# A change to a kernel

A Trainium2 kernel in raw Bass. Each change is traced through the code before it is run; then its result is given, and at the end why.

## The inputs

From the reference program:

~~~python
D_MODEL = 1024
BATCH = 1
SEQ = 256
DEPTH = 1
N_META = 16
BLOCK = 128
PAD_FRONT = BLOCK - N_META
HEAD_DIM = 64
FOX_HEADS = 8
SWA_Q_HEADS = 8
SWA_KV_HEADS = 2
WINDOW = 128
N_BUCKETS = 32
MAX_DISTANCE = 128
D_FF = 2816
EPS = 1e-6
NEG = -1e30
FORGET_BIAS_INIT = 2.0
FOX_W = FOX_HEADS * HEAD_DIM
SWA_QW = SWA_Q_HEADS * HEAD_DIM
SWA_KVW = SWA_KV_HEADS * HEAD_DIM
D_IN = 3 * FOX_W + FOX_HEADS + SWA_QW + 2 * SWA_KVW + 2 * D_MODEL
CHUNK = 64
CONV_CH = D_MODEL // 2
CONV_WIDTH = 31
RET_HEADS = 8
RET_DV = (D_MODEL // 2) // RET_HEADS
RET_DK = RET_DV // 2
D_MIX = CONV_CH + RET_HEADS * RET_DV
N_MEM = 256
XATTN_HEADS = 4
XATTN_HEAD_DIM = D_MODEL // XATTN_HEADS
D_FF_2 = 4 * D_MODEL
ROPE_BASE = 10000.0
IN_SPLITS = (CONV_CH, CONV_CH, RET_HEADS * RET_DK, RET_HEADS * RET_DK, RET_HEADS * RET_DV, RET_HEADS * RET_DV)
D_IN_2 = sum(IN_SPLITS)
_drawn_inputs = setup_inputs
def setup_inputs(seed=0):
    out = dict(first_inputs(seed))
    for name, value in second_inputs(seed + 1).items():
        if name != "x":
            out[name + "_2"] = value
    return out
def setup_inputs(seed=0):
    import zlib
    import numpy as np
    out = dict(_drawn_inputs(seed))
    spreads = {}
    factors = {'forget_bias': 2.85,
     'swa_q_norm': 4.727,
     'swa_k_norm': 5.326,
     'swa_sinks': 8.0,
     'norm_mix_w_2': 3.348,
     'conv_b_2': 3.731,
     'conv_ln_w_2': 6.958,
     'conv_ln_b_2': 7.993,
     'ret_gn_w_2': 8.0,
     'norm_xattn_w_2': 8.0,
     'norm_mem_w_2': 8.0,
     'norm_mlp_w_2': 12.037}
    for name, (base, spread) in spreads.items():
        noise = np.random.default_rng([zlib.crc32(name.encode()), seed]).standard_normal(out[name].shape)
        drawn = base * np.exp(spread * noise) if base else spread * noise
        out[name] = __import__('jax').numpy.asarray(drawn.astype(out[name].dtype))
    for name, factor in factors.items():
        out[name] = (out[name] * factor).astype(out[name].dtype)
    return out
~~~

## The kernel

This version passes the check below. Parts that the changes do not touch are left out, as marked.

~~~python
from contextlib import ExitStack
import numpy as np
import concourse.bass as bass
from concourse import mybir
F32 = mybir.dt.float32
F32R = mybir.dt.float32r
I32 = mybir.dt.int32
ALU = mybir.AluOpType
ACT = mybir.ActivationFunctionType
AX = mybir.AxisListType
P = 128
D = 1024
KT = D // P
HALF = KT // 2
NX = 256
META = 16
T = NX + META
SEG = P + META
W2 = 2 * SEG
FF = 2816
FT = FF // P
FF2 = 4096
F2T = FF2 // P
HEADS = 8
HD = 64
EPS = 1e-6
NEG = -1e30
WINDOW = 128
BUCKETS = 32
CONV = 512
TAPS = 31
XH_DIM = 256
# ... lines 33 to 45 left out
]
V_FOXQ, V_FOXK, V_SWAQ, V_SWAK, V_FBIAS, V_FREQ, V_CONVB, V_LNW, V_LNB, V_GNW, V_SINK = (
    0, 1, 2, 3, 4, 5, 6, 10, 14, 18, 22)
# ... lines 49 to 54 stand in the diff
    first, sizes, banks = {}, [], []
    for name, n, tiles, groups, ring in PHASES:
        first[name] = (len(sizes), len(banks))
        sizes += [tiles] * n
        banks += [(len(banks) + i) % ring for i in range(groups)]
    need = [max([p + 1 for p in range(g) if banks[p] == b], default=0) for g, b in enumerate(banks)]
    return first, sizes, banks, need
def build(nc, io):
# ... lines 63 to 67 left out
        at = c if like is None else like
        assert at not in plain
        return c + 1 - (len(plain) if at > plain[0] else 0)
    ctx = ExitStack()
    with ctx:
        def sem(name):
            return ctx.enter_context(nc.semaphore(name))
        top = [((nc.sbuf_base + 63) // 64) * 64]
        def place(name, shape, dt=F32, at=None):
            size = int(np.prod(shape[1:])) * 4
            size = (size + 31) // 32 * 32
            where = top[0] if at is None else at[0]
            t = nc.alloc_sbuf_tensor_at(name, shape, dt, offset=where)
            if at is None:
                top[0] += size
            else:
                at[0] += size
                assert at[0] <= nc.sbuf_usable_end, (name, at[0])
            return t
# ... lines 87 to 89 left out
        x2 = place("x2", [P, KT, 2, W2], F32R)
        res = place("res", [P, KT, W2])
        ones = place("ones", [P, P])
# ... lines 93 to 98 stand in the diff
        epsc = place("epsc", [P, 2])
        rstd = place("rstd", [P, W2])
        root = place("root", [P, 4])
        inv = place("inv", [P, 4])
        sqsum = place("sqsum", [P, W2])
        work_at = top[0]
        sq = place("sq", [P, 2, W2])
# ... lines 106 to 114 stand in the diff
        hid2 = place("hid2", [P, 2 * F2T * NX], F32R, at)
        at = [area]
# ... lines 117 to 121 left out
        vm = place("vm", [HD + META, 640], F32, at)
# ... lines 123 to 125 left out
        rel = place("rel", [P, HEADS, SEG + T], F32, at)
        att = place("att", [P, 2, 3 * SEG], F32, at)
# ... lines 128 to 138 stand in the diff
        fexp = place("fexp", [HEADS, T], F32, at)
        fmin = place("fmin", [HEADS, T], F32, at)
# ... lines 141 to 144 left out
        onehot = place("onehot", [BUCKETS + 1, REL_X + REL_M], F32, at)
        relrow = place("relrow", [HEADS, REL_X + REL_M], F32, at)
        vt = place("vt", [P, 2, T], F32, at)
        assert at[0] <= gate_at + 16 * NX * 4
        at = [area]
# ... lines 150 to 171 left out
        decay = place("decay", [P, HEADS, 384], F32, at)
        at = [glu_at]
        qx = place("qx", [P, KT, NX], F32, at)
        at = [v2_at]
        vmem = place("vmem", [P, 2, D], F32, at)
        at = [decay_at]
# ... lines 178 to 180 left out
        at = [area + 2 * F2T * NX * 4]
# ... lines 182 to 185 left out
        at = [area]
        outb = place("outb", [P, KT, NX], F32, at)
        ps = [ctx.enter_context(nc.psum_tensor(f"bank{i}", [P, 512], F32)) for i in range(8)]
# ... lines 189 to 207 left out
        const_in, pos_in = sem("const_in"), sem("pos_in")
        ones_set, mask_set = sem("ones_set"), sem("mask_set")
        angle_step = sem("angle_step")
# ... lines 211 to 219 stand in the diff
        table_set, rel_const, rel_mm, rel_row, rel_out, rel_in = (
            sem(s) for s in ("table_set", "rel_const", "rel_mm", "rel_row", "rel_out", "rel_in"))
# ... lines 222 to 243 left out
        def seg(ap):
            return ap.rearrange("p (s t) -> p s t", s=2)[:, :, 0:P]
# ... lines 246 to 255 left out
        def hid(low, j, n):
            count = FT if n == T else F2T
# ... lines 258 to 260 left out
        def bodies(eng, n, per, body):
            count = n // per
# ... lines 263 to 271 left out
        def split_hi(act, c0, per, i, j):
# ... lines 273 to 277 left out
            tiles = sizes[c] if static else sizes[c0 + per + j]
# ... lines 279 to 281 left out
            nc.scalar.activation(whi[:, s, 0:tiles * P], raw[:, s, 0:tiles * P], ACT.Copy).then_inc(w_hi, 1)
        def split_lo(dve, c0, per, i, j):
# ... lines 284 to 288 left out
            tiles = sizes[c] if static else sizes[c0 + per + j]
# ... lines 290 to 299 left out
        def strip(out, s, tiles, rhs, start=True, stop=True, at=0, before=None, begin=0, end=None):
# ... lines 301 to 314 left out
        def token_sums(out, src, toks, cols, start, stop):
            n = cols.shape[-1]
            for b, tok in enumerate(toks):
                mm = nc.tensor.matmul(out[:, b * n:(b + 1) * n], src[:, tok:tok + P], cols, start=start and b == 0,
                                      stop=stop and b == len(toks) - 1)
            return mm
# ... lines 321 to 324 left out
        def blocks(width):
            return (0, P, SEG) if width == T else (0, P)
        one_col = ones[:, 0:1]
        head_cols = same[:, :].rearrange("p (h d) -> p h d", h=2)[:, :, 0]
# ... lines 329 to 332 left out
        def pe_stat(pe, n, full):
# ... lines 334 to 336 left out
            token_sums(STAT, sqsum, blocks(T if full else NX), one_col, True, True).then_inc(stat_mm, 1)
        def pe_norm(pe, n, full):
# ... lines 339 to 341 left out
            spread(STAT[:, P:], inv, blocks(T if full else NX)).then_inc(norm_bc, 1)
# ... lines 343 to 353 left out
        def act_x(n, m, full):
            nc.scalar.activation(x_tile(0, m, full), res_tile(m, full), ACT.Copy, scale=gain(n, m)).then_inc(x_hi, 1)
        def act_square(n, m, full, par):
            opens = isinstance(m, int) and m == (0 if n else HALF)
            dst = sqsum if opens else sq[:, par, :]
            nc.scalar.activation(flat_or_two(dst, full), res_tile(m, full), ACT.Square).then_inc(sq_ready, 1)
        def dve_square(dve, n, m, full, par):
            if isinstance(m, int) and m == 0:
                return
            width = T if full else NX
# ... lines 364 to 371 left out
        def act_norm(act, n, full):
            width = T if full else NX
            nb = len(blocks(width))
            act.wait_ge(stat_mm, n + 1)
            nc.scalar.activation(root[:, 0:nb], STAT[:, 0:nb], ACT.Sqrt, bias=epsc[:, 0:1],
                                 scale=1.0 / D).then_inc(norm_sd, 1)
# ... lines 378 to 402 left out
        def pe_ff_in(pe, name, n, width):
            c0, g0 = first[name]
            rhs = x_rhs("all" if width == T else "packed")
            def body(i, edge):
                for j in range(4):
# ... lines 408 to 413 left out
                    strip(out[:, 0:width], (c0 + j) % RING, KT, rhs, before=before).then_inc(pe_done, 1)
# ... lines 415 to 419 left out
        def act_ff_in(act, name, n, width):
            c0, g0 = first[name]
            f = ffs[name[:2]]
            def body(i, edge):
                for j in range(4):
# ... lines 425 to 428 left out
                    if j % 2 == 0:
                        act.wait_ge(acc_free, g0 + 4 * i + j + 1)
                        nc.scalar.activation(sg[:, 0:width], tg[:, 0:width], ACT.Silu).then_inc(f["silu"], 1)
                    else:
                        act.wait_ge(f["prod"], u + 1)
                        nc.scalar.activation(hid(0, u, width), hd[:, 0:width], ACT.Copy).then_inc(f["hhi"], 1)
            bodies(act, counts[name], 4, body)
        def dve_ff_in(dve, name, n, width):
# ... lines 437 to 442 left out
            def body(i, edge):
                for j in range(4):
# ... lines 445 to 451 left out
                    if j % 2 == 0:
                        nc.vector.tensor_tensor(tg[:, 0:width], out, rstd[:, 0:width], ALU.mult).then_inc(acc_free, 1)
                        if not head:
                            hidden_lo(u - 1)
                    else:
                        nc.vector.tensor_tensor(tu[:, 0:width], out, rstd[:, 0:width], ALU.mult).then_inc(acc_free, 1)
# ... lines 458 to 466 left out
        def pe_residual(pe, name, cpm, width, rhs, ready, late=0):
            c0, g0 = first[name]
            tiles = sizes[c0]
# ... lines 470 to 475 left out
            def head():
# ... lines 477 to 481 left out
                for j in range(2):
                    one(outs[j], j, begin=tiles - late, before=None if j else ready).then_inc(pe_done, 1)
            def body(i, edge):
# ... lines 485 to 487 left out
                for j in range(2 if opening and late else 0, per):
# ... lines 489 to 492 left out
                    wait = (lambda t: ready(q * tiles + t)) if opening and m == 0 else None
# ... lines 494 to 507 left out
        def dve_residual(dve, name, n, full, cpm, scale, prep=True):
            c0, g0 = first[name]
            width = T if full else NX
            per = 2 * cpm if cpm > 1 else 4
            mpb = per // cpm
            def body(i, edge):
                for j in range(per):
                    if j % cpm == cpm - 1:
# ... lines 516 to 519 left out
                        if full:
                            nc.vector.scalar_tensor_tensor(res_tile(k, full), flat_or_two(out, full), scale,
                                                           res_tile(k, full), ALU.mult, ALU.add).then_inc(acc_free, 1)
                        else:
                            nc.vector.scalar_tensor_tensor(res_tile(k, full), two(out[:, 0:NX]), scale,
                                                           res_tile(k, full), ALU.mult, ALU.add).then_inc(res_half, 1)
                            dve.wait_ge(res_half, k + (halves[name] + 1))
                            nc.vector.scalar_tensor_tensor(res_tile(k, full), two(out[:, NX:2 * NX]), scale,
                                                           res_tile(k, full), ALU.mult, ALU.add).then_inc(acc_free, 1)
# ... lines 529 to 540 left out
        QKT = 13
        V_FIRST, GATES = 14, 19
        PAIRS = 8
        STEP0 = 18
        def qk_tile(t):
            if t < 4:
                return kn[:, t, :], T, V_FOXK
            if t < 8:
                return qn[:, t - 4, :], NX, V_FOXQ
# ... lines 550 to 555 stand in the diff
            return p if p < 4 else 4
        def pe_mix_chunk(pe, q):
            pe.wait_ge(w_lo, splits(mc + q))
            out = start_group(pe, mg, 1, q, 0)
            wide = q < 5 or q == 9 or V_FIRST <= q < GATES
            rhs = x_rhs("all" if wide else "x")
            strip(out[:, 0:T if wide else NX], (mc + q) % RING, KT, rhs,
# ... lines 563 to 580 left out
        def pe_mix_extra(pe, q):
            if q == 0:
# ... lines 583 to 602 stand in the diff
                pe.wait_ge(norm_r, N_MIX + 1)
                nc.tensor.matmul(ps[4][0:HEADS, 0:REL_X], table[:, :], onehot[:, 0:REL_X], start=True, stop=True)
                nc.tensor.matmul(ps[5][0:HEADS, 0:REL_M], table[:, :], onehot[:, REL_X:], start=True,
                                 stop=True).then_inc(rel_mm, 1)
            if q == 8:
                pe.wait_ge(f_dve, 6)
                pe.wait_ge(rel_row, 2)
                for tt, tok in enumerate((0, SEG)):
                    mm = nc.tensor.matmul(ps[5][:, tt * HEADS:(tt + 1) * HEADS], cum[:, tok:tok + P],
                                          ident[0:HEADS, 0:HEADS], start=True, stop=True)
                mm.then_inc(cq_mm, 1)
# ... lines 614 to 621 stand in the diff
                    mm = nc.tensor.transpose(v_bank(t)[:, b * P:(b + 1) * P], vt[:, t % 2, tok:tok + P], ident[:, :])
                mm.then_inc(v_tr, 1)
# ... lines 624 to 633 stand in the diff
                    mm = nc.tensor.matmul(ps[4 + half][:, lo:lo + n], qn[b:b + HD, p, tok:tok + P],
                                          kn[b:b + HD, kt, 0:n], start=True, stop=True)
            mm.then_inc(at_s, 1)
# ... lines 637 to 643 stand in the diff
                    nc.tensor.transpose(bank[:, n * P:(n + 1) * P], att[:, half, lo:lo + P], ident[:, :])
                nc.tensor.transpose(bank[:, 3 * P:4 * P], attm[:, half, :], ident[:, :]).then_inc(at_tr, 1)
        def pe_values(pe, p):
            col = p * P if p < 4 else 512
            pe.wait_ge(at_pt, 2 * p + 2)
            if p == 0:
                pe.wait_ge(v_copied, 4 * (GATES - V_FIRST))
            else:
                pe.wait_ge(o_lo, p)
            halves = [(b, slice(col + b, col + b + HD)) for b in (0, HD)]
# ... lines 654 to 684 left out
        def act_turned(act, p):
            for half, bank in enumerate(turn_banks):
                act.wait_ge(at_tr, 2 * p + half + 1)
                if p:
                    act.wait_ge(at_pv, p)
                nc.scalar.activation(pts[:, half, :], bank[:, :], ACT.Copy).then_inc(at_pt, 1)
# ... lines 691 to 696 stand in the diff
                                     bias=vecs[0:HEADS, V_FBIAS:V_FBIAS + 1]).then_inc(f_act, 1)
                act.wait_ge(f_act, 1)
                nc.scalar.activation(fexp[:, :], fabs[:, :], ACT.Exp, scale=-1.0).then_inc(f_act, 1)
                act.wait_ge(f_act, 2)
                nc.scalar.activation(flog[:, :], fexp[:, :], ACT.Ln, bias=ones[0:HEADS, 0:1]).then_inc(f_act, 1)
            if 3 <= q < 3 + QKT:
                t = q - 3
                dst, width, _ = qk_tile(t)
                act.wait_ge(acc_free, mg + t + 2)
# ... lines 706 to 721 stand in the diff
                nc.scalar.activation(relrow[:, REL_X:], ps[5][0:HEADS, 0:REL_M], ACT.Copy).then_inc(rel_row, 1)
            if V_FIRST + 2 <= q <= GATES + 1:
                t = q - 2 - V_FIRST
                col = slice(t * P, (t + 1) * P)
                act.wait_ge(v_tr, t + 1)
                nc.scalar.activation(v0[:, col], v_bank(t)[:, 0:P], ACT.Copy).then_inc(v_copied, 1)
                for b, at_col in ((0, P), (HD, 3 * P)):
                    nc.scalar.activation(vm[b:b + META, t * P + b:t * P + b + HD],
                                         v_bank(t)[b:b + META, at_col + b:at_col + b + HD], ACT.Copy).then_inc(v_copied, 1)
                nc.scalar.activation(v1[:, col], v_bank(t)[:, 2 * P:3 * P], ACT.Copy).then_inc(v_copied, 1)
        def act_softmax(act, u):
            half = u % 2
# ... lines 734 to 740 left out
            if u >= 8:
                h = head(u)
                nc.scalar.activation(small[:, 12 + 2 * half:14 + 2 * half], neg, ACT.Exp,
                                     bias=vecs[:, V_SINK + h:V_SINK + h + 1]).then_inc(at_exp, 1)
# ... lines 745 to 748 left out
        def act_heads_out(act, t):
            act.wait_ge(at_pv, t + 1)
            nc.scalar.activation(oy2[:, t, 0, :], ps[7][:, 0:NX], ACT.Copy).then_inc(o_hi, 1)
        def dve_mix(dve):
            dve.wait_ge(angle_step, ANGLE_STEPS)
            dve.wait_ge(vec_in, 16)
            for q in range(STEP0):
# ... lines 756 to 777 stand in the diff
                if q == 2:
                    dve_forget_scan(dve)
# ... lines 780 to 784 left out
            for p in range(PAIRS):
                dve_scores(dve, 2 * p)
                dve_scores(dve, 2 * p + 1)
                dve_probs(dve, p)
# ... lines 789 to 799 stand in the diff
        def dve_mix_read(dve, q):
            out = ps[banks[mg + q]]
# ... lines 802 to 804 left out
            elif q <= QKT:
                dst, width, _ = qk_tile(q - 1)
                if width == T:
                    nc.vector.tensor_tensor(dst, out[:, 0:T], rstd[:, 0:T], ALU.mult).then_inc(acc_free, 1)
                else:
                    nc.vector.tensor_tensor(two(dst), two(out[:, 0:NX]), seg(rstd[:, :]), ALU.mult).then_inc(acc_free, 1)
# ... lines 811 to 826 left out
        def dve_forget_scan(dve):
# ... lines 828 to 831 left out
            nc.vector.tensor_tensor_scan(cum[:, P:SEG], fones[:, P:SEG], fa[:, P:SEG], 0.0, ALU.mult,
                                         ALU.add).then_inc(f_dve, 1)
            dve.wait_ge(f_dve, 4)
            nc.vector.tensor_tensor_scan(cum[:, 0:P], fones[:, 0:P], fa[:, 0:P], cum[:, SEG - 1:SEG], ALU.mult,
                                         ALU.add).then_inc(f_dve, 1)
            dve.wait_ge(f_dve, 5)
            nc.vector.tensor_tensor_scan(cum[:, SEG:T], fones[:, SEG:T], fa[:, SEG:T], cum[:, P - 1:P], ALU.mult,
                                         ALU.add).then_inc(f_dve, 1)
        def dve_scores(dve, u):
            h, half = head(u), u % 2
            a, out = att[:, half, :], ps[4 + half]
            top_two, neg = small[:, 2 * half:2 * half + 2], small[:, 4 + 2 * half:6 + 2 * half]
            if u < 8:
                if u == 0:
# ... lines 846 to 852 stand in the diff
                                               mask[:, SEG:], ALU.add, ALU.add).then_inc(at_bias, 1)
                dve.wait_ge(at_bias, 2 * u + 2)
                bias, least = bm[:, :], (-3.0e38, -3.0e38)
            else:
                if u == 8:
                    dve.wait_ge(rel_in, 80)
                bias, least = rel[:, h, :], (vecs[:, V_SINK + h:V_SINK + h + 1],) * 2
# ... lines 860 to 868 left out
        def dve_probs(dve, p):
            total, inverse = small[:, 8:12], small[:, 16:20]
            dve.wait_ge(at_exp, exps(2 * p + 1))
            if p >= 4:
                nc.vector.tensor_tensor(total, total, small[:, 12:16], ALU.add).then_inc(at_sum, 1)
                dve.wait_ge(at_sum, p - 3)
            nc.vector.reciprocal(inverse, total).then_inc(at_inv, 1)
# ... lines 876 to 895 left out
        def act_branch(act):
            for m in range(KT):
# ... lines 898 to 903 left out
                nc.scalar.activation(oy2[:, 8 + m, 0, :], hd[:, 0:NX], ACT.Copy).then_inc(y_hi, 1)
        def dve_branch(dve):
# ... lines 906 to 908 left out
            for m in range(KT):
# ... lines 910 to 919 left out
                nc.vector.tensor_tensor(hd[:, 0:NX], tg[:, 0:NX], tu[:, 0:NX], ALU.add).then_inc(y_step, 1)
# ... lines 921 to 937 left out
        def pe_mixb(pe):
            for q in range(STEPS):
# ... lines 940 to 959 left out
                if MEM0 < q <= MEM0 + KT:
                    e = q - MEM0 - 1
                    pe.wait_ge(m_sq, e + 1)
                    token_sums(ps[5], msq[:, e % 2, :], blocks(NX), one_col, e == 0, e == KT - 1).then_inc(m_stat, 1)
                if q == 15:
                    pe.wait_ge(m_inv, 1)
                    pe.wait_ge(rot_step, 12)
                    spread(ps[7], col_inv[:, 0, :], blocks(NX)).then_inc(m_bc, 1)
                if 9 <= q < 13:
# ... lines 969 to 972 left out
                    nc.tensor.matmul(ps[6 + e % 2][:, 0:NX], swap[:, :], qr[:, e, :], start=True, stop=True).then_inc(rot_mm, 1)
# ... lines 974 to 1052 left out
        def act_mixb(act):
            for q in range(STEPS):
# ... lines 1055 to 1073 left out
                if q == MEM0 + KT + 1:
                    act.wait_ge(m_stat, KT)
                    nc.scalar.activation(col_root[:, 0, 0:2], ps[5][:, 0:2], ACT.Sqrt, bias=epsc[:, 0:1],
                                         scale=1.0 / D).then_inc(m_sd, 1)
# ... lines 1078 to 1094 left out
                if q == LN0 + 3:
                    act.wait_ge(ln_var, 1)
                    nc.scalar.activation(col_root[:, 2, 0:2], ps[5][:, 0:2], ACT.Sqrt, bias=epsc[:, 0:1],
                                         scale=1.0 / CONV).then_inc(ln_sd, 1)
            act_conv_out(act)
        def act_conv_out(act):
            for t in range(4):
                act.wait_ge(ln_n, t + 1)
                nc.scalar.activation(cy[:, t, :], cy[:, t, :], ACT.Silu,
                                     bias=vecs[:, V_LNB + t:V_LNB + t + 1]).then_inc(ln_z, 1)
# ... lines 1105 to 1107 left out
        def act_retention(act, r):
# ... lines 1109 to 1114 left out
            if r >= 5 and r % 2 == 1 and (r - 5) // 2 < 4:
# ... lines 1116 to 1119 left out
                nc.scalar.activation(col_root[:, 1, :], ps[3][:, 0:4], ACT.Sqrt, bias=epsc[:, 0:1],
                                     scale=1.0 / HD).then_inc(gn_sd, 1)
# ... lines 1122 to 1188 left out
        def dve_mixb_read(dve, q):
# ... lines 1190 to 1193 left out
            elif q < 20:
                dst = tu if q % 2 else tg
# ... lines 1196 to 1302 left out
        def pe_xvalues(pe, h):
# ... lines 1304 to 1307 left out
            for dt in range(2):
                col = h * XH_DIM + dt * P
# ... lines 1310 to 1346 left out
        def dve_xattn(dve):
            for m in range(XSTEPS + 3):
# ... lines 1349 to 1351 left out
                if m < XSTEPS:
# ... lines 1353 to 1356 left out
                    else:
# ... lines 1358 to 1360 left out
                        dst = tu if e % 2 else tg
                        nc.vector.tensor_tensor(dst[:, 0:NX], out, memr[:, :], ALU.mult).then_inc(acc_free, 1)
# ... lines 1363 to 1379 left out
        def dve_xprobs(dve, h):
            s = xsmall[:, h, :]
            dve.wait_ge(xs_exp, 2 * h + 2)
            nc.vector.reciprocal(s[:, 6:8], s[:, 4:6]).then_inc(xs_inv, 1)
# ... lines 1384 to 1406 left out
        def act_up(act):
            def body(i, edge):
                for j in range(4):
# ... lines 1410 to 1413 left out
                    nc.scalar.activation(hid(0, 4 * i + j, NX), hd[:, 0:NX], ACT.Copy).then_inc(up_hhi, 1)
# ... lines 1415 to 1440 left out
        block = ctx.enter_context(nc.Block())
        @block.sync
        def _(sp):
# ... lines 1444 to 1446 left out
            for name, n, tiles, *_ in PHASES:
                c0 = first[name][0]
                w = io[f"w_{name}"]
                def load(j, i, sp=sp, c0=c0, tiles=tiles, w=w):
# ... lines 1451 to 1457 left out
                    sp.dma_start(raw[:, (c0 + j) % RING, 0:tiles * P], w[4 * i + j]).then_inc(w_in[(c0 + j) % RING], 16)
# ... lines 1459 to 1475 left out
        def _(pool):
            nc.gpsimd.memset(ones[:, :], 1.0).then_inc(ones_set, 1)
            nc.gpsimd.memset(epsc[:, 0:1], EPS).then_inc(ones_set, 1)
            nc.gpsimd.memset(epsc[:, 1:2], HD * EPS).then_inc(ones_set, 1)
            steps = 0
            for m in range(HALF):
# ... lines 1482 to 1487 left out
                if m:
                    pool.wait_ge(pool_sq, steps)
# ... lines 1490 to 1496 stand in the diff
            def done(ins):
                step[0] += 1
# ... lines 1499 to 1503 left out
            done(nc.gpsimd.tensor_scalar(angle[:, :], posf[:, :], vecs[:, V_FREQ:V_FREQ + 1], None, ALU.mult))
            magic = 1.5 * 2.0 ** 23
            for period, bits in ((512 * np.pi, 10), (2 * np.pi, 15)):
# ... lines 1507 to 1509 left out
                for p in range(3):
                    scale = 2.0 ** (np.floor(np.log2(abs(rest))) + 1 - bits)
# ... lines 1512 to 1521 left out
            pool.dma_start(onehot[:, :], io["onehot"]).then_inc(rel_const, 16)
# ... lines 1523 to 1541 left out
            for col, n, start in ((0, P, 255), (P, META, REL_X + 255), (SEG, P, 127), (SEG + P, META, REL_X + 127),
                                  (2 * SEG, P, 255)):
                src = bass.AP(rel_wide, start, [[HEADS * rel_row_size - 1, P], [rel_row_size, HEADS], [1, n]])
                pool.dma_start(rel[:, :, col:col + n], src).then_inc(rel_in, 16)
# ... lines 1546 to 1548 left out
            pool.dma_start(decay[:, :, :], io["decay"]).then_inc(decay_in, 16)
        @block.scalar
        def _(act):
# ... lines 1552 to 1555 left out
            act.dma_start(ident[:, :], io["ident"]).then_inc(ident_in, 16)
            act.dma_start(vecs[:, :], io["vecs"]).then_inc(vec_in, 16)
# ... lines 1558 to 1560 left out
            nc.scalar.activation(whi[:, 0, 0:HALF * P], raw[:, 0, 0:HALF * P], ACT.Copy).then_inc(head_hi, 1)
            act.wait_ge(gain_in, 16)
            for part in range(4):
# ... lines 1564 to 1566 left out
                if part == 0:
                    act.wait_ge(w_in[0], 16)
                    nc.scalar.activation(whi[:, 0, HALF * P:KT * P], raw[:, 0, HALF * P:KT * P],
                                         ACT.Copy).then_inc(w_hi, 1)
# ... lines 1571 to 1591 left out
        def _(dve):
# ... lines 1593 to 1603 left out
            for k in range(3):
# ... lines 1605 to 1609 left out
                nc.vector.tensor_tensor(sqsum[:, 0:T], sqsum[:, 0:T], sq[:, (k + 1) % 2, 0:T], ALU.add).then_inc(sq_added, 1)
            dve.wait_ge(pool_sq, 7)
            dve.wait_ge(sq_added, 3)
            nc.vector.tensor_tensor(sqsum[:, 0:T], sqsum[:, 0:T], sg[:, 0:T], ALU.add).then_inc(sq_added, 1)
# ... lines 1614 to 1616 left out
            dve_branch(dve)
            dve_residual(dve, "wo", N_F2, False, 1, 1.0)
# ... lines 1619 to 1625 stand in the diff
            dve_residual(dve, "xo", N_MLP, False, 1, 1.0)
            dve_up(dve)
# ... lines 1628 to 1632 left out
        @block.tensor
        def _(pe):
            pe.wait_ge(ones_set, 3)
            for _ in range(WARM):
                nc.tensor.matmul(ps[7][:, 0:P], ones[:, :], ones[:, :], start=True, stop=True)
# ... lines 1638 to 1644 stand in the diff
                        lambda k: pe.wait_ge(y_lo, k + 1), late=1)
            pe_ff_in(pe, "f2in", N_F2, NX)
# ... lines 1647 to 1655 left out
            pe_stat(pe, N_FINAL, False)
            pe_norm(pe, N_FINAL, False)
# ... lines 1658 to 1663 stand in the diff
        for i in range(half):
            swap[h * RDK + half + i, h * RDK + i] = -1.0
            swap[h * RDK + i, h * RDK + half + i] = 1.0
    freq = np.float32(10000.0) ** (-np.arange(half, dtype=np.float32) / np.float32(half))
    freq = np.tile(freq, P // half).astype(np.float32).reshape(P, 1)
    def bucket(d):
        small = BUCKETS // 2
        large = small + int(np.log(max(d, 1) / small) / np.log(128 / small) * (BUCKETS - small) + 1e-9)
        return max(d, 0) if d < small else min(large, BUCKETS - 1)
    onehot = np.zeros((BUCKETS + 1, REL_X + REL_M), np.float32)
    for v in range(REL_X):
        d = 255 - v
        onehot[bucket(d) if 0 <= d < WINDOW else BUCKETS, v] = 1.0
    for v in range(REL_M):
        onehot[bucket(271 - v), REL_X + v] = 1.0
    log_g = np.log1p(-np.exp2(-5.0 - np.arange(HEADS)))
    j, i = np.arange(P)[:, None], np.arange(NX)[None, :]
# ... lines 1681 to 1687 stand in the diff
    a = w.reshape(k // P // tiles, tiles, P, m // P, P).transpose(3, 0, 2, 1, 4)
    return a.reshape(-1, P, tiles * P)
def kernel(**inputs):
    import concourse.bacc as bacc
    from concourse.bass_utils import run_bass_kernel_spmd as run
    a = {k: np.asarray(v) for k, v in inputs.items()}
    const = shape_constants()
    def turns(x, y):
        return np.stack([strips(x), strips(y)], axis=1).reshape(-1, P, KT * P)
# ... lines 1697 to 1704 left out
    cut = np.cumsum([512, 512, 512, HEADS, 512, 128, 128, D])
# ... lines 1706 to 1723 left out
    arrays["gains"] = np.concatenate([columns(a[k].reshape(-1)) for k in (
        "ffn1_norm", "mix_norm", "ffn2_norm", "norm_mix_w_2", "norm_xattn_w_2", "norm_mlp_w_2", "norm_f_w_2",
        "norm_mem_w_2")], axis=1)
    twice = [np.tile(a[k][0], 2).reshape(P, 1) for k in ("fox_q_norm", "fox_k_norm", "swa_q_norm", "swa_k_norm")]
    fbias = np.zeros((P, 1), np.float32)
    fbias[:HEADS, 0] = a["forget_bias"][0]
    arrays["vecs"] = np.concatenate(twice + [fbias, const["freq"]] + [
        columns(a[k]) for k in ("conv_b_2", "conv_ln_w_2", "conv_ln_b_2", "ret_gn_w_2")
    ] + [np.broadcast_to(a["swa_sinks"][0], (P, HEADS))], axis=1)
# ... lines 1733 to 1739 stand in the diff
    io = {k[3:]: nc.dram_tensor(k, v.shape, mybir.dt.from_np(v.dtype), kind="ExternalInput").ap()
          for k, v in arrays.items()}
    io["out"] = nc.dram_tensor("out", (P, KT, NX), F32, kind="ExternalOutput").ap()
    build(nc, io)
    got = run(nc, [arrays], core_ids=[0]).results[0]["out"]
    return np.ascontiguousarray(got.transpose(2, 1, 0).reshape(1, NX, D))
~~~

## The check

Each version is built for the chip and then run in the instruction-level simulator with its race detector on. The run must end, and the outputs must be finite and agree with the reference within bounds. A version can fail by a data race, a semaphore race, a deadlock, NaN or inf, wrong values, a read of memory that it has not written, or a refusal by the build. The simulator fills memory that was never written with NaN and refuses most reads of bytes that still belong to an earlier tile.

## Change 1, to the kernel above

~~~diff
--- before.py
+++ after.py
@@ -49,6 +49,10 @@
 V_COLS = V_SINK + HEADS
 N_F1, N_MIX, N_F2, N_MIXB, N_XATT, N_MLP, N_FINAL, N_MEM = range(8)
 ANGLE_STEPS = 19
+BATCH = 5
+ZW = 2 * BATCH - 2 + HD
+SEL_KQ, SEL_BIAS, SEL_LOW, SEL_ROW = ZW, 2 * ZW, 2 * ZW + 1, 2 * ZW + 2
+SEL_COLS = 2 * ZW + 2 + 2 * BATCH
 REL_X = 384
 REL_M = 272
 def plan():
@@ -93,6 +97,7 @@
         same = place("same_head", [P, P])
         ident = place("ident", [P, P])
         swap = place("swap", [P, P])
+        sel = place("sel", [P, SEL_COLS])
         gains = place("gains", [P, 8 * KT])
         vecs = place("vecs", [P, V_COLS])
         convw = place("convw", [P, 4 * TAPS])
@@ -106,9 +111,8 @@
         tg = place("tg", [P, W2])
         tu = place("tu", [P, W2])
         sg = place("sg", [P, W2])
+        hd_at = top[0]
         hd = place("hd", [P, W2])
-        qk_root = place("qk_root", [P, 2, 6])
-        qk_inv = place("qk_inv", [P, 2, 6])
         angle = place("angle", [P, NX])
         area = top[0]
         at = [area]
@@ -128,11 +132,17 @@
         mask = place("mask", [P, SEG + T], F32, at)
         attm = place("attm", [P, 2, P], F32, at)
         cq = place("cq", [P, 16], F32, at)
-        qk_wide = place("qk_wide", [P, 2, 6 * HD], F32, at)
+        qk_row = place("qk_row", [P, BATCH, P], F32R, at)
+        qk_hi = place("qk_hi", [P, SEG], F32R, at)
+        qk_pair = place("qk_pair", [P, T], F32R, at)
         small = place("small", [P, 24], F32, at)
         at = [work_at]
         bm = place("bm", [P, SEG + T], F32, at)
         pts = place("pts", [P, 2, 512], F32, at)
+        assert at[0] <= hd_at
+        at = [hd_at]
+        qk_root = place("qk_root", [P, SEG], F32, at)
+        qk_inv = place("qk_inv", [P, SEG], F32, at)
         at = [gate_at]
         fa = place("fa", [HEADS, T], F32, at)
         fabs = place("fabs", [HEADS, T], F32, at)
@@ -211,9 +221,9 @@
         ffs = {f: {s: sem(f"{f}_{s}") for s in ("silu", "prod", "hhi", "hlo")} for f in ("f1", "f2")}
         up_prod, up_hhi, up_hlo = sem("up_prod"), sem("up_hhi"), sem("up_hlo")
         out_tile, out_done = sem("out_tile"), sem("out_done")
-        qk_sq, qk_ss, qk_sd, qk_r, qk_bc, qk_n = (
-            sem(s) for s in ("qk_sq", "qk_ss", "qk_sd", "qk_r", "qk_bc", "qk_n"))
-        qk_inv_set = sem("qk_inv_set")
+        qk_sq, qk_ss, qk_sd, qk_inv_set, qk_hi_set, qk_r, qk_bc, qk_n = (
+            sem(s) for s in ("qk_sq", "qk_ss", "qk_sd", "qk_inv_set", "qk_hi_set", "qk_r", "qk_bc", "qk_n"))
+        qk_const = sem("qk_const")
         v_tr, v_copied = sem("v_tr"), sem("v_copied")
         f_act, f_dve = sem("f_act"), sem("f_dve")
         cq_mm, cq_copied, ck_out, ck_in = (sem(s) for s in ("cq_mm", "cq_copied", "ck_out", "ck_in"))
@@ -550,6 +560,22 @@
             if t == 8:
                 return kn[:, 4, :], T, V_SWAK
             return qn[:, t - 5, :], NX, V_SWAQ
+        BATCHES = ((0, 4), (4, 8), (8, QKT))
+        SQRT_AT = (7, 11, 16)
+        SPREADS = {8: (0, 1), 9: (2, 3), 12: (4, 5, 6, 7), 17: (8, 9, 10), 18: (11, 12)}
+        NORMED = {9: (0, 1), 10: (2, 3), 13: (4, 5), 14: (6, 7), 18: (8, 9), 19: (10, 11, 12)}
+        def batch(t):
+            return next((b, t - a, e - a) for b, (a, e) in enumerate(BATCHES) if a <= t < e)
+        def batch_width(b):
+            return SEG if qk_tile(BATCHES[b][0])[1] == T else P
+        def qk_slot(t):
+            if t in (0, 2, 8):
+                return ps[6][:, 0:T]
+            if t in (1, 3):
+                return ps[3][:, 0:T]
+            bank = ps[6] if t in (4, 5, 11, 12) else ps[3]
+            at_col = 0 if t in (4, 6, 9, 11) else NX
+            return bank[:, at_col:at_col + NX]
         def head(u):
             return u if u < 8 else (u - 8) // 2 + 4 * (u % 2)
         def key_tile(p):
@@ -583,20 +609,34 @@
                 pe_stat(pe, N_MIX, True)
             if q == 1:
                 pe_norm(pe, N_MIX, True)
-            if 4 <= q < 4 + QKT:
-                t = q - 4
-                pe.wait_ge(qk_r, t + 1)
-                if t:
-                    pe.wait_ge(qk_n, t)
-                for b, tok in enumerate(blocks(qk_tile(t)[1])):
-                    mm = nc.tensor.transpose(ps[6][:, tok:tok + P], qk_wide[:, t % 2, b * P:(b + 1) * P], ident[:, :])
-                mm.then_inc(qk_bc, 1)
             if 3 <= q < 3 + QKT:
                 t = q - 3
+                b, n, count = batch(t)
                 pe.wait_ge(qk_sq, t + 1)
-                if t:
-                    pe.wait_ge(qk_sd, t)
-                token_sums(ps[7], sq[:, t % 2, :], blocks(qk_tile(t)[1]), head_cols, True, True).then_inc(qk_ss, 1)
+                if n == 0 and b:
+                    pe.wait_ge(qk_sd, b)
+                wide = qk_tile(t)[1] == T
+                at_col = (0 if wide else SEL_KQ) + 2 * (BATCH - 1) - 2 * n
+                cols = SEG if wide else P
+                for half in range(2):
+                    to = 0 if wide or half == 0 else batch_width(b) - P
+                    mm = nc.tensor.matmul(ps[7][half * HD:(half + 1) * HD, to:to + cols], sel[:, at_col:at_col + HD],
+                                          sq[:, t % 2, half * P:half * P + cols], start=n == 0, stop=n == count - 1)
+                mm.then_inc(qk_ss, 1)
+            if q in SPREADS:
+                tiles = SPREADS[q]
+                pe.wait_ge(qk_r, 2 * batch(tiles[0])[0] + 2)
+                if q == 8:
+                    pe.wait_ge(qk_const, 2)
+                if q in (9, 12, 18):
+                    pe.wait_ge(qk_n, {9: 2, 12: 4, 18: 9}[q])
+                if q == 17:
+                    pe.wait_ge(qk_n, 8)
+                    pe.wait_ge(v_copied, 4)
+                for t in tiles:
+                    values = qk_pair[:, :] if qk_tile(t)[1] == T else seg(qk_pair[:, :])
+                    mm = nc.tensor.matmul(qk_slot(t), qk_row[:, batch(t)[1], :], values, start=True, stop=True)
+                mm.then_inc(qk_bc, 1)
             if q == 6:
                 pe.wait_ge(rel_const, 32)
                 pe.wait_ge(table_set, 1)
@@ -614,8 +654,10 @@
             if V_FIRST < q <= GATES:
                 t = q - 1 - V_FIRST
                 pe.wait_ge(acc_free, mg + q)
-                if t:
-                    pe.wait_ge(qk_sd, QKT)
+                if t == 0:
+                    pe.wait_ge(qk_n, 8)
+                else:
+                    pe.wait_ge(qk_sd, len(BATCHES))
                 if t >= 2:
                     pe.wait_ge(v_copied, 4 * t)
                 for b, tok in enumerate((0, P, SEG, HD)):
@@ -624,10 +666,12 @@
         def pe_scores(pe, p):
             kt = key_tile(p)
             if p == 0:
-                pe.wait_ge(qk_n, QKT)
+                pe.wait_ge(qk_n, 8)
                 pe.wait_ge(cq_copied, 1)
             else:
                 pe.wait_ge(at_max, 4 * p)
+            if p == 4:
+                pe.wait_ge(qk_n, QKT)
             for tok, lo, n in ((0, 0, SEG), (P, SEG, T)):
                 for half in range(2):
                     b = HD * half
@@ -637,7 +681,9 @@
         turn_banks = (ps[6], ps[3])
         def pe_turn(pe, p):
             pe.wait_ge(at_norm, 5 * p + 5)
-            if p:
+            if p == 0:
+                pe.wait_ge(qk_n, QKT)
+            else:
                 pe.wait_ge(at_pt, 2 * p)
             for half, bank in enumerate(turn_banks):
                 for n, lo in enumerate((0, SEG, 2 * SEG)):
@@ -691,6 +737,12 @@
         def act_mix_extra(act, q):
             if q == 0:
                 act_norm(act, N_MIX, True)
+                act.wait_ge(const_in, 64)
+                nc.scalar.activation(qk_row[:, :, :].rearrange("p n (h d) -> p (n h) d", h=2),
+                                     sel[:, SEL_ROW:SEL_ROW + 2 * BATCH].unsqueeze(2).to_broadcast([P, 2 * BATCH, HD]),
+                                     ACT.Copy).then_inc(qk_const, 1)
+                nc.scalar.activation(qk_pair[:, :], sel[:, 0:1].to_broadcast([P, T]), ACT.Copy,
+                                     scale=0.0).then_inc(qk_const, 1)
             if q == 1:
                 act.wait_ge(acc_free, mg + 1)
                 nc.scalar.activation(fabs[:, :], fa[:, :], ACT.Abs,
@@ -706,16 +758,21 @@
                 if t >= 2:
                     act.wait_ge(qk_ss, t - 1)
                 nc.scalar.activation(sq[:, t % 2, 0:width], dst, ACT.Square).then_inc(qk_sq, 1)
-            if 4 <= q < 4 + QKT:
-                t = q - 4
-                n = 2 * len(blocks(qk_tile(t)[1]))
-                is_q = qk_tile(t)[2] in (V_FOXQ, V_SWAQ)
-                act.wait_ge(qk_ss, t + 1)
-                if t >= 2:
-                    act.wait_ge(qk_r, t - 1)
-                nc.scalar.activation(qk_root[:, t % 2, 0:n], ps[7][:, 0:n], ACT.Sqrt,
-                                     bias=epsc[:, 1:2] if is_q else epsc[:, 0:1],
-                                     scale=1.0 if is_q else 1.0 / HD).then_inc(qk_sd, 1)
+            if q in SQRT_AT:
+                b = SQRT_AT.index(q)
+                n = batch_width(b)
+                bias = (epsc[:, 0:1], epsc[:, 1:2], sel[:, SEL_BIAS:SEL_BIAS + 1])[b]
+                act.wait_ge(qk_ss, BATCHES[b][1])
+                if b:
+                    act.wait_ge(qk_inv_set, b)
+                nc.scalar.activation(qk_root[:, 0:n], ps[7][:, 0:n], ACT.Sqrt, bias=bias).then_inc(qk_sd, 1)
+            if q - 1 in SQRT_AT:
+                b = SQRT_AT.index(q - 1)
+                n = batch_width(b)
+                act.wait_ge(qk_inv_set, b + 1)
+                if b:
+                    act.wait_ge(qk_r, 2 * b)
+                nc.scalar.activation(qk_hi[:, 0:n], qk_inv[:, 0:n], ACT.Copy).then_inc(qk_hi_set, 1)
             if q == 7:
                 act.wait_ge(rel_mm, 1)
                 nc.scalar.activation(relrow[:, 0:REL_X], ps[4][0:HEADS, 0:REL_X], ACT.Copy).then_inc(rel_row, 1)
@@ -756,22 +813,7 @@
                 if q == 0:
                     split_lo(dve, mc, 1, q, LEAD)
                     dve_norm(dve, N_MIX, True)
-                if 4 <= q < 4 + QKT:
-                    t = q - 4
-                    n = 2 * len(blocks(qk_tile(t)[1]))
-                    dve.wait_ge(qk_sd, t + 1)
-                    if t >= 2:
-                        dve.wait_ge(qk_bc, t - 1)
-                    nc.vector.reciprocal(qk_inv[:, t % 2, 0:n], qk_root[:, t % 2, 0:n]).then_inc(qk_inv_set, 1)
-                    dve.wait_ge(qk_inv_set, t + 1)
-                    nc.vector.tensor_copy(qk_wide[:, t % 2, 0:n * HD].rearrange("p (n d) -> p n d", d=HD),
-                                          qk_inv[:, t % 2, 0:n].unsqueeze(2).to_broadcast([P, n, HD])).then_inc(qk_r, 1)
-                if 5 <= q < 5 + QKT:
-                    t = q - 5
-                    dst, width, col = qk_tile(t)
-                    dve.wait_ge(qk_bc, t + 1)
-                    nc.vector.scalar_tensor_tensor(dst, dst, vecs[:, col:col + 1], ps[6][:, 0:width], ALU.mult,
-                                                   ALU.mult).then_inc(qk_n, 1)
+                dve_qk_norm(dve, q)
                 dve_mix_read(dve, q)
                 if q == 0:
                     dve_forget_min(dve)
@@ -789,11 +831,38 @@
                 if p:
                     dve_heads_low(dve, p - 1)
                 for q in (STEP0 + 2 * p, STEP0 + 2 * p + 1):
+                    dve_qk_norm(dve, q)
                     dve_mix_read(dve, q)
                     split_lo(dve, mc, 1, q, LEAD)
             dve_mix_read(dve, STEP0 + 2 * PAIRS)
             split_lo(dve, mc, 1, STEP0 + 2 * PAIRS, LEAD)
             dve_heads_low(dve, PAIRS - 1)
+        def dve_qk_norm(dve, q):
+            if q in SQRT_AT:
+                b = SQRT_AT.index(q)
+                n = batch_width(b)
+                dve.wait_ge(qk_sd, b + 1)
+                if b:
+                    dve.wait_ge(qk_r, 2 * b)
+                nc.vector.reciprocal(qk_inv[:, 0:n], qk_root[:, 0:n]).then_inc(qk_inv_set, 1)
+            if q - 1 in SQRT_AT:
+                b = SQRT_AT.index(q - 1)
+                dve.wait_ge(qk_hi_set, b + 1)
+                if b == 0:
+                    dve.wait_ge(qk_const, 2)
+                else:
+                    dve.wait_ge(qk_bc, 2 * b)
+                n = batch_width(b)
+                for half, at_col, own in ((0, 0, slice(0, n)), (1, SEG, slice(n - P, n))):
+                    rows = slice(half * HD, (half + 1) * HD)
+                    nc.vector.scalar_tensor_tensor(qk_pair[rows, at_col:at_col + own.stop - own.start], qk_hi[rows, own],
+                                                   sel[rows, SEL_LOW:SEL_LOW + 1], qk_inv[rows, own], ALU.mult,
+                                                   ALU.add).then_inc(qk_r, 1)
+            for t in NORMED.get(q, ()):
+                dst, width, col = qk_tile(t)
+                dve.wait_ge(qk_bc, next(i + 1 for i, tiles in enumerate(SPREADS.values()) if t in tiles))
+                nc.vector.scalar_tensor_tensor(dst, dst, vecs[:, col:col + 1], qk_slot(t), ALU.mult,
+                                               ALU.mult).then_inc(qk_n, 1)
         def dve_heads_low(dve, t):
             dve.wait_ge(o_hi, t + 1)
             nc.vector.tensor_tensor(oy2[:, t, 1, :], ps[7][:, 0:NX], oy2[:, t, 0, :], ALU.subtract).then_inc(o_lo, 1)
@@ -846,7 +915,7 @@
                     dve.wait_ge(cq_copied, 1)
                     dve.wait_ge(ck_in, 16)
                     dve.wait_ge(mask_set, 5)
-                    dve.wait_ge(qk_n, QKT)
+                    dve.wait_ge(qk_ss, QKT)
                 nc.vector.scalar_tensor_tensor(bm[:, 0:SEG], ckb[:, h, 0:SEG], cq[:, h:h + 1], mask[:, 0:SEG],
                                                ALU.add, ALU.add).then_inc(at_bias, 1)
                 nc.vector.scalar_tensor_tensor(bm[:, SEG:], ckb[:, h, :], cq[:, HEADS + h:HEADS + h + 1],
@@ -1490,7 +1559,7 @@
                     nc.gpsimd.tensor_tensor(sg[:, 0:T], sg[:, 0:T], hd[:, 0:T], ALU.add).then_inc(pool_sq, 1)
                     steps += 1
             pool.wait_ge(res_in[3], 16)
-            for dst, name in ((same, "same"), (swap, "swap"), (convw, "convw")):
+            for dst, name in ((same, "same"), (swap, "swap"), (convw, "convw"), (sel, "sel")):
                 pool.dma_start(dst[:, :], io[name]).then_inc(const_in, 16)
             pool.dma_start(posi[:, :], io["positions"]).then_inc(pos_in, 16)
             step = [0]
@@ -1619,7 +1688,7 @@
             dve_ff_in(dve, "f2in", N_F2, NX)
             dve_residual(dve, "f2out", N_MIXB, False, 2, 0.5)
             dve.wait_ge(glu_zero, 1)
-            dve.wait_ge(const_in, 48)
+            dve.wait_ge(const_in, 64)
             dve_mixb(dve)
             dve_residual(dve, "wo2", N_XATT, False, 1, 1.0)
             dve_xattn(dve)
@@ -1638,7 +1707,7 @@
             pe.wait_ge(head_lo, 1)
             pe_ff_in(pe, "f1in", N_F1, T)
             pe_residual(pe, "f1out", 2, T, ffn_rhs[T], lambda k: pe.wait_ge(ffs["f1"]["hlo"], k + 1))
-            pe.wait_ge(const_in, 48)
+            pe.wait_ge(const_in, 64)
             pe_mix(pe)
             pe_branch(pe)
             pe_residual(pe, "wo", 1, NX, pair_rhs(oy2, 8),
@@ -1658,6 +1727,14 @@
 def shape_constants():
     eye = np.eye(P, dtype=np.float32)
     block = np.kron(np.eye(2), np.ones((HD, HD))).astype(np.float32)
+    sel, row = np.zeros((P, SEL_COLS), np.float32), np.arange(P)
+    for at_col, value in ((0, 1.0 / HD), (SEL_KQ, 1.0)):
+        for h in range(2):
+            for copy in range(2):
+                sel[h * HD:(h + 1) * HD, at_col + 2 * (BATCH - 1) + copy * HD // 2 + h] = value
+    sel[:, SEL_BIAS] = np.where(row % (HD // 2) < 2, EPS, HD * EPS)
+    sel[:, SEL_LOW] = np.where(row % HD < HD // 2, 0.0, -1.0)
+    sel[:, SEL_ROW:] = row[:, None] % (HD // 2) == np.arange(2 * BATCH)
     half = RDK // 2
     swap = np.zeros((P, P), np.float32)
     for h in range(P // RDK):
@@ -1681,7 +1758,7 @@
     seen = j // HD <= i // HD
     full = np.exp(log_g[:, None, None] * np.abs(i - j)) * seen * RDK ** -0.5
     decay = np.concatenate([full, full[:, :, 0:P]], axis=2).transpose(1, 0, 2)
-    return {"ident": eye, "same": block, "swap": swap, "freq": freq,
+    return {"ident": eye, "same": block, "swap": swap, "freq": freq, "sel": sel,
             "onehot": onehot, "decay": np.ascontiguousarray(decay.astype(np.float32))}
 def strips(w, tiles=KT):
     k, m = w.shape
@@ -1733,7 +1810,7 @@
     arrays["convw"] = a["conv_w_2"].T.reshape(4, P, TAPS).transpose(1, 0, 2).reshape(P, 4 * TAPS)
     arrays["positions"] = np.broadcast_to(a["positions_2"].reshape(1, NX), (P, NX))
     arrays["rel_table"] = a["rel_bias_table"]
-    for k in ("ident", "same", "swap", "onehot", "decay"):
+    for k in ("ident", "same", "swap", "sel", "onehot", "decay"):
         arrays[k] = const[k]
     nc = bacc.Bacc("TRN2", target_bir_lowering=False, num_devices=1)
     arrays = {f"in_{k}": np.ascontiguousarray(v) for k, v in arrays.items()}
~~~

### Trace

1. The hunks in order:
   - Constants: `BATCH`=5, `ZW`=72, `SEL_KQ`=72, `SEL_BIAS`=144, `SEL_LOW`=145, `SEL_ROW`=146, `SEL_COLS`=156.
   - SBUF: `sel` is new. `qk_root` and `qk_inv` move over `hd`. `qk_wide` gives way to `qk_row`, `qk_hi` and `qk_pair`.
   - Semaphores: `qk_hi_set` and `qk_const` are new.
   - Helpers: `BATCHES`, `SQRT_AT`, `SPREADS`, `NORMED` and `qk_slot` (banks 3 and 6).
   - PE: sums gather in bank 7, spreads go to banks 3 and 6, and waits change before V transposes, scores and turns.
   - ACT: builds `qk_row`, zeroes `qk_pair`, takes one root per batch and writes `qk_hi`.
   - DVE: the per-tile work becomes `dve_qk_norm`, also called for q≥18. The wait before `bm` becomes `qk_ss`.
   - Pool and host: a fourth constant DMA, `const_in` 64 and the `sel` contents.

2. Space over `hd`. From `work_at`, sq is 2304 bytes and tg, tu, sg are 1152 each, so `hd_at` is +5760. `bm` 1664 plus `pts` 4096 is 5760, so the new assert holds with equality. `qk_root` and `qk_inv` take 576 each, exactly hd's 1152. f1's uses of hd are covered by waits: PE waits for `hlo` in f1out, and ACT and DVE then wait, directly or in turn, for PE's later work. The full SBUF total cannot be formed; the area list grows by 1152 bytes.

3. `sel` window. Nonzero columns are 8+32·copy+h, and the window starts at 8-2n. Output row is therefore 2n+32·copy+h, at most 41 for n=4. The window ends at column 72 at most. The q window, offset by 72, ends at 144. The bias column gives EPS to rows with row%32<2, which is tile 8 in batch 2. This agrees.

4. Bank 7 accumulation. The halves write partitions 0:64 and 64:128 in different quadrants. The Trainium skill's PSUM page says a `first_mm` clears only the bank by the quadrants it writes, so `start=n == 0` in each half leaves the other alone. In batch 2 the start tile is the wide tile 8 (144 columns), and narrow tiles add at 0 and 16. PE waits `qk_sd` ≥ b before reopening the bank, and ACT reads after `qk_ss` ≥ 4, 8, 13. That closes the bank conflict.

5. Constants. Pool issues four DMAs of 16, reaching 64. PE, ACT and DVE wait for 64 in the printed lines. ACT writes `qk_row` and the zeros after `act_norm`, hence after `stat_mm` and f1out's matmuls. Every `qk_pair` byte has a writer before PE reads it, since q==8 waits `qk_const` ≥ 2.

6. First batch by hand.
   - q=7: ACT takes the root on `qk_ss` ≥ 4 (PE, q=6) and `qk_sd` becomes 1. DVE takes the reciprocal and `qk_inv_set` becomes 1.
   - q=8: ACT sets `qk_hi_set` to 1. DVE writes two halves and `qk_r` becomes 2. PE waits `qk_r` ≥ 2 and spreads (0, 1).
   - q=9: DVE waits `qk_bc` ≥ 1 and norms two tiles, `qk_n`=2. PE waits 2 and spreads (2, 3).
   - q=10: DVE waits `qk_bc` ≥ 2, and `qk_n` becomes 4.

   `mm.then_inc(qk_bc, 1)` stands after the `for t in tiles` loop, so each key of `SPREADS` gives one increment: q=8→1, 9→2, 12→3, 17→4, 18→5. The `NORMED` wait counts keys the same way.

7. Middle batch.
   - q=11: the root waits `qk_ss` ≥ 8 and the reciprocal waits `qk_r` ≥ 2; both are met.
   - q=12: DVE executes `dve.wait_ge(qk_bc, 2 * b)` with b=1, needing 2. Keys 8 and 9 supplied it. `qk_r` becomes 4, PE waits `qk_r` ≥ 4 and `qk_n` ≥ 4, and spreads (4..7), so `qk_bc`=3.
   - q=13 and 14 wait `qk_bc` ≥ 3, and `qk_n` reaches 8. PE's V tile 0 at q=15 waits `qk_n` ≥ 8, which is met.

8. Last batch. At q=16 the root waits `qk_ss` ≥ 13 (PE, q=15), giving `qk_sd`=3 and `qk_inv_set`=3. At q=17 ACT waits `qk_inv_set` ≥ 3 and `qk_r` ≥ 4, so `qk_hi_set`=3. DVE at q=17 has b=2 and waits `qk_bc` ≥ 4. Is the fourth increment available? By then keys 8, 9 and 12 have given 3. Batch 1 has only one spread key, so 2·b overstates the count.

9. Who gives the fourth? PE at q=17 first executes `pe.wait_ge(qk_r, 2 * batch(tiles[0])[0] + 2)`. `tiles[0]`=8 lies in batch 2, so it needs 6. `qk_r` is 4, and its fifth and sixth increments are the two `scalar_tensor_tensor` writes of `qk_pair` that follow DVE's own wait. DVE waits for PE's q=17 spread, and PE's q=17 spread waits for DVE. No other printed line increments `qk_bc` or `qk_r`. The cycle holds whatever the hidden pacing.

10. Remaining places. Bank reuse: q=17 waits `qk_n` ≥ 8 and `v_copied` ≥ 4. q=18 rewrites bank 6 after `qk_n` ≥ 9 while DVE reads tile 9 from bank 3. These are ordered. `bm` over `sq` is guarded by `qk_ss` ≥ 13, the last read of sq. `v_bank` is left out, so its exact banks rest unread.

11. Operand values of the narrow spread. `seg(qk_pair[:, :])` splits 272 columns into two of 136, so the second block reads 136..263. DVE writes the second half at `SEG`=144..271. Is this shift covered elsewhere? `seg(rstd[:, :])` splits 288 into 144, but `qk_pair` is `[P, T]`. The second block of every q tile would thus take inverses eight tokens off, and its first eight columns come from the first half's meta columns. Those values would be finite and wrong, but they show only at the final comparison.

12. Weighing. Two faults stand. The shifted view gives wrong values, visible only in a finished run. The wait of 4 on a semaphore that can only be at 3 stops DVE and PE at q=17 on every schedule, so no output is written. No race or unwritten read was found before that point in the printed lines. The forecast is a deadlock between `qk_bc` and `qk_r`.

Verdict before the run: it deadlocks (chance of passing: 2 in 100).

### Result

The version deadlocked.

~~~text
DeadlockException: Deadlock detected!
simulate(): machine quiescent with 20 timeline(s) still parked — deadlock:
  core 0 I-10445: parked on SemWait { wait: SyncWait { sync_type: semaphore, id: 105, ant_name: Some("w_lo"), wait_mode: sem_ge_reg, wait_value: None, wait_reg: Some("SP_tmp_260") }, receive_overhead_ns: 0 }
  core 0 I-1224: parked on SemWait { wait: SyncWait { sync_type: semaphore, id: 156, ant_name: Some("v_tr"), wait_mode: sem_ge_imm, wait_value: Some(3), wait_reg: None }, receive_overhead_ns: 8 }
  core 0 I-2886: parked on SemWait { wait: SyncWait { sync_type: semaphore, id: 153, ant_name: Some("qk_bc"), wait_mode: sem_ge_imm, wait_value: Some(4), wait_reg: None }, receive_overhead_ns: 7 }
[cut]
~~~

## Trying a fix

Steps 8 and 9 found it: I-2886, parked on `qk_bc` at 4, is DVE's `2 * b` at q=17; I-1224, on `v_tr` at 3, is ACT behind PE. The message is cut. The wait must follow keys, `b + 1`; step 11's shifted view is mended too.

~~~diff
--- before.py
+++ after.py
@@ -635,6 +635,8 @@
                     pe.wait_ge(v_copied, 4)
                 for t in tiles:
-                    values = qk_pair[:, :] if qk_tile(t)[1] == T else seg(qk_pair[:, :])
-                    mm = nc.tensor.matmul(qk_slot(t), qk_row[:, batch(t)[1], :], values, start=True, stop=True)
+                    parts = ((0, 0, T),) if qk_tile(t)[1] == T else ((0, 0, P), (P, SEG, P))
+                    for to, tok, cols in parts:
+                        mm = nc.tensor.matmul(qk_slot(t)[:, to:to + cols], qk_row[:, batch(t)[1], :],
+                                              qk_pair[:, tok:tok + cols], start=True, stop=True)
                 mm.then_inc(qk_bc, 1)
             if q == 6:
@@ -852,5 +854,5 @@
                     dve.wait_ge(qk_const, 2)
                 else:
-                    dve.wait_ge(qk_bc, 2 * b)
+                    dve.wait_ge(qk_bc, b + 1)
                 n = batch_width(b)
                 for half, at_col, own in ((0, 0, slice(0, n)), (1, SEG, slice(n - P, n))):
~~~

With `b + 1`, DVE waits for 2 and then 3, the last spread that read `qk_pair` before each rewrite. Narrow tiles now read columns 0..127 and 144..271, where DVE wrote them, in two complete matmuls on disjoint columns of one bank, so no space is added. `qk_bc` still rises once per key. The risk left is the unread order of PE and DVE from q=18 on and the hidden `v_bank`; a pass is likely. Chance of passing: 84 in 100.

The patched version passed the check.

The finished run confirms that the cycle at q=17 is gone and that the outputs agree with the reference. The patch cures it: `b + 1` still guards each rewrite of `qk_pair`, and no order is added. Each narrow tile gives up its single matmul for two. The column hunk was not run alone, so step 11's fault rests on the code; the patched version was not run on a chip.

## Why change 1 failed

A wait must not need an increment that can come only after it. That this wait broke the rule follows from the code's own counts. Before the change each tile gave one `qk_bc` increment, and DVE's `dve.wait_ge(qk_bc, t - 1)` counted the same tiles, so the two agreed.

The Trainium skill's page on hangs lists unsatisfiable semaphore waits as a cause, so a chip would hang too (not run).

The trace in hindsight. Steps 8 and 9 decided it, and both hold: the formula counted two spreads for each earlier batch, and the missing one stood behind DVE's own wait.

Step 11's second fault stands by the code, but no run shows its wrong values: the first run stopped at q=17, and the patched version mends both places at once.

Step 10 left `v_bank` open because its lines are left out. The patched version passed with those lines as they are, so the check found no conflict there; the banks themselves remain unread.

To carry over. When work moves from one item per step to uneven batches, count the increments each batch really gives and compare every wait formula with that running total. When a view that halves a buffer is put on a new buffer, check that half its width equals the offset at which the second half is written.
